# A change to a kernel

A Trainium2 kernel in Tile for eight cores. Each change is traced through the code before it is run; then its result is given, and at the end why.

## The inputs

From the reference program:

~~~python
D_MODEL = 2048
BATCH = 1
SEQ = 512
DEPTH = 1
DEC_BATCH = 1
DEC_SEQ = 1024
PAST_LEN = 128
HEAD_DIM = 64
N_HEADS_A = 16
N_KV_HEADS_A = 4
GROUP_A = N_HEADS_A // N_KV_HEADS_A
WINDOW = 128
BLOCK = 128
N_HEADS_B = 8
D_A = N_HEADS_A * HEAD_DIM
D_KV_A = N_KV_HEADS_A * HEAD_DIM
D_B = N_HEADS_B * 2 * HEAD_DIM
D_MIX = D_A + D_B
SPLIT_WIDTHS = [D_A, D_KV_A, D_KV_A, D_A, D_B, D_B, D_B, D_B]
D_IN_PROJ = sum(SPLIT_WIDTHS)
SPLIT_POINTS = [int(c) for c in np.cumsum(SPLIT_WIDTHS)[:-1]]
NUM_BUCKETS = 32
MAX_DISTANCE = 128
EPS = 1e-6
kernel_name = "hymba_swa_sink_diffattn_t5bias_encoder"
_drawn_inputs = setup_float32
def setup_float32(seed: int = 0) -> dict:
    key = jax.random.key(0)
    ks = jax.random.split(key, 13)
    f32 = jnp.float32
    return {
        "x_prompt": jax.random.normal(ks[0], (BATCH, SEQ, D_MODEL), f32),
        "x_sample": jax.random.normal(ks[1], (DEC_BATCH, DEC_SEQ, D_MODEL), f32),
        "norm_g": 1.0 + 0.05 * jax.random.normal(ks[2], (DEPTH, D_MODEL), f32),
        "w_in": jax.random.normal(ks[3], (DEPTH, D_MODEL, D_IN_PROJ), f32) * D_MODEL ** -0.5,
        "w_out": jax.random.normal(ks[4], (DEPTH, D_MIX, D_MODEL), f32) * D_MIX ** -0.5,
        "sink": 0.5 * jax.random.normal(ks[5], (DEPTH, N_HEADS_A), f32),
        "lambda_q1": 0.1 * jax.random.normal(ks[6], (DEPTH, HEAD_DIM), f32),
        "lambda_k1": 0.1 * jax.random.normal(ks[7], (DEPTH, HEAD_DIM), f32),
        "lambda_q2": 0.1 * jax.random.normal(ks[8], (DEPTH, HEAD_DIM), f32),
        "lambda_k2": 0.1 * jax.random.normal(ks[9], (DEPTH, HEAD_DIM), f32),
        "subln_g": 1.0 + 0.05 * jax.random.normal(ks[10], (DEPTH, 2 * HEAD_DIM), f32),
        "rel_bias": 0.1 * jax.random.normal(ks[11], (NUM_BUCKETS, N_HEADS_A + N_HEADS_B), f32),
        "final_g": 1.0 + 0.05 * jax.random.normal(ks[12], (D_MODEL,), f32),
    }
def setup_float32(seed=0):
    import zlib
    import numpy as np
    out = dict(_drawn_inputs(seed))
    spreads = {}
    factors = {'sink': 8.0, 'lambda_q1': 6.483, 'lambda_k2': 8.0, 'subln_g': 3.083}
    for name, (base, spread) in spreads.items():
        noise = np.random.default_rng([zlib.crc32(name.encode()), seed]).standard_normal(out[name].shape)
        drawn = base * np.exp(spread * noise) if base else spread * noise
        out[name] = __import__('jax').numpy.asarray(drawn.astype(out[name].dtype))
    for name, factor in factors.items():
        out[name] = (out[name] * factor).astype(out[name].dtype)
    return out
def setup_inputs():
    return {k: jnp.asarray(v).astype(jnp.bfloat16) for k, v in setup_float32(0).items()}
~~~

## The kernel

This version passes the check below.

~~~python
import numpy as np
import ml_dtypes
from concourse import bass, mybir
from concourse.libnrt import PhysicalAddress, get_dma_mask_from_physical, logical_to_physical_core_id
BF = mybir.dt.bfloat16
F32 = mybir.dt.float32
ACTF = mybir.ActivationFunctionType
OP = mybir.AluOpType
AX = mybir.AxisListType
GROUPS = [list(range(8))]
D = 2048
EPS = 1e-6
KB_ = 1024
def input_shard_spec():
    return {}
def _bucket(rel):
    n = abs(rel)
    if n < 8:
        b = n
    else:
        b = 15
        for lo, hi, v in ((8, 12, 8), (12, 16, 9), (16, 23, 10), (23, 32, 11), (32, 46, 12), (46, 64, 13), (64, 91, 14)):
            if lo <= n < hi:
                b = v
    return b + (16 if rel > 0 else 0)
def _consts():
    oh = np.zeros((32, 512), np.float32)
    mask = np.ones((3, 512), np.float32)
    for i in range(511):
        rel = 255 - i
        oh[_bucket(rel), i] = 1.0
        if abs(rel) > 128:
            mask[0:2, i] = 0.0
    ident = np.eye(128, dtype=np.float32)
    anti = ident[::-1].copy()
    pair = (np.arange(128)[:, None] % 32 == np.arange(128)[None, :] % 32).astype(np.float32) / D
    bf = ml_dtypes.bfloat16
    return oh.astype(bf), mask, ident.astype(bf), anti.astype(bf), pair
def kernel(tc, ins, outs):
    nc = tc.nc
    oh_np, mask_np, ident_np, anti_np, pair_np = _consts()
    c_oh = nc.inline_tensor(oh_np, name="c_oh")
    c_mask = nc.inline_tensor(mask_np, name="c_mask")
    c_id = nc.inline_tensor(ident_np, name="c_id")
    c_anti = nc.inline_tensor(anti_np, name="c_anti")
    c_pair = nc.inline_tensor(pair_np, name="c_pair")
    w_in = ins["w_in"][0]
    w_out = ins["w_out"][0]
    xs = ins["x_sample"][0]
    xp = ins["x_prompt"][0]
    u_dram = nc.dram_tensor("u_scratch", [3, 512], BF)
    pidS = nc.sync.partition_id()
    pidP = nc.gpsimd.partition_id()
    with (
        tc.sbuf_pool(name="map", bufs=1) as mp,
        tc.sbuf_pool(name="keep", bufs=1) as kp,
        tc.sbuf_pool(name="work", bufs=2) as wk,
        tc.psum_pool(name="psum", bufs=1) as ps,
    ):
        def mtile(shape, dt, name, off):
            return mp.tile(shape, dt, name=name, offset=off)
        xT = [mtile([128, 8, 8, 128], BF, f"xT{b}", b * 16 * KB_) for b in range(3)]
        Wt = mtile([128, 16, 384], BF, "Wt", 48 * KB_)
        Wg = mtile([128, 16, 512], BF, "Wg", 60 * KB_)
        xown = [mtile([128, 2, 1024], BF, f"xown{b}", (112 + 4 * b) * KB_) for b in range(3)]
        mine = [mtile([128, 8, 128], BF, f"mine{b}", (106 + 2 * b) * KB_) for b in range(3)]
        WO_OFF = [0, 4, 8, 12, 116, 120, 124, 16, 20, 24, 28, 48, 52, 56, 32, 36]
        xsrc = [xs[0:512], xs[512:1024], xp]
        par = pidS % 2
        def load_x(b):
            rows = bass.ds((pidS // 2) * 128, 128)
            nc.sync.dma_start(out=xown[b][:, 0, :], in_=xsrc[b][rows, bass.ds(par * 1024, 1024)])
            nc.sync.dma_start(out=xown[b][:, 1, :], in_=xsrc[b][rows, bass.ds((1 - par) * 1024, 1024)])
        load_x(0)
        ident = kp.tile([128, 128], BF, name="ident")
        nc.scalar.dma_start(out=ident[:], in_=c_id[:, :])
        grow = kp.tile([8, 128], BF, name="grow")
        nc.sync.dma_start(out=grow[:], in_=ins["norm_g"][0].rearrange("(k p) -> k p", p=128)[bass.ds(par * 8, 8), :])
        w_k = w_in.rearrange("(k p) c -> p k c", p=128)
        def load_w(kg):
            sl = slice(kg * 4, kg * 4 + 4)
            o = []
            own = lambda c0: bass.ds(pidS * 128 + c0, 128)
            prs = lambda c0: bass.ds((pidS // 2) * 64 + c0, 64)
            for dst, src in ((Wt[:, sl, 0:128], own(2560)), (Wt[:, sl, 128:256], own(3584)), (Wt[:, sl, 256:384], own(0)),
                             (Wg[:, sl, 0:64], prs(1024)), (Wg[:, sl, 64:128], prs(1280)), (Wg[:, sl, 128:256], own(1536)),
                             (Wg[:, sl, 256:384], own(4608)), (Wg[:, sl, 384:512], own(5632))):
                o.append(nc.sync.dma_start(out=dst, in_=w_k[:, sl, src]))
            return o
        rb = kp.tile([32, 3], BF, name="rb")
        nc.sync.dma_start(out=rb[:, 0:2], in_=ins["rel_bias"][:, bass.ds(pidS * 2, 2)])
        nc.sync.dma_start(out=rb[:, 2:3], in_=ins["rel_bias"][:, bass.ds(pidS + 16, 1)])
        load_w(0)
        w_after = load_w(2)
        oh = kp.tile([32, 512], BF, name="oh")
        nc.scalar.dma_start(out=oh[:], in_=c_oh[:, :])
        mask = kp.tile([3, 512], F32, name="mask")
        nc.scalar.dma_start(out=mask[:], in_=c_mask[:, :])
        anti = kp.tile([128, 128], BF, name="anti")
        nc.scalar.dma_start(out=anti[:], in_=c_anti[:, :])
        load_x(1)
        load_w(1)
        load_x(2)
        load_w(3)
        bcon = kp.tile([128, 4], BF, name="bcon")
        nc.sync.dma_start(out=bcon[:, 0:1], in_=ins["rel_bias"][15:16, bass.ds(pidS + 16, 1)].partition_broadcast(128))
        nc.sync.dma_start(out=bcon[:, 1:2], in_=ins["rel_bias"][31:32, bass.ds(pidS + 16, 1)].partition_broadcast(128))
        nc.sync.dma_start(out=bcon[:, 2:4], in_=ins["sink"][0:1, bass.ds(pidS * 2, 2)].partition_broadcast(128))
        lam4 = kp.tile([128, 4, 64], BF, name="lam4")
        for i, n in enumerate(("lambda_q1", "lambda_k1", "lambda_q2", "lambda_k2")):
            nc.sync.dma_start(out=lam4[:, i, :], in_=ins[n][0:1, :].partition_broadcast(128))
        subr = kp.tile([128, 128], BF, name="subr")
        nc.sync.dma_start(out=subr[:], in_=ins["subln_g"][0:1, :].partition_broadcast(128))
        pair = kp.tile([128, 128], F32, name="pair")
        nc.sync.dma_start(out=pair[:], in_=c_pair[:, :])
        neghalf = kp.tile([128, 1], F32, name="neghalf")
        nc.vector.memset(neghalf[:], -0.5)
        obs = [kp.tile([128, 129], F32, name=f"ob{i}") for i in range(3)]
        for i in range(3):
            nc.vector.memset(obs[i][:, 128:129], (128 * EPS) ** 0.5)
        gT = kp.tile([128, 8], F32, name="gT")
        pg = ps.tile([128, 8], BF, name="pg", tag="tp")
        nc.tensor.transpose(pg[:], grow[:], ident[0:8, 0:8])
        nc.vector.tensor_copy(gT[:], pg[:])
        mas = [kp.tile([128, 8, 2, 32], BF, name=f"ma{u}") for u in range(6)]
        cm1 = tc.collective(replica_groups=GROUPS, shared_outs=[t[:] for t in xT] + [t[:] for t in mas[:3]], sems=9)
        cc1 = cm1.__enter__()
        def prep(b):
            x2 = xown[b]
            junk = mtile([128, 1024], BF, f"junkA{b}", 124 * KB_)
            junk2 = mtile([128, 1024], BF, f"junkB{b}", 126 * KB_)
            ss = wk.tile([128, 2], F32, name=f"ss{b}", tag="ssx")
            nc.scalar.activation(junk[:], x2[:, 1, :], ACTF.Square, scale=D ** -0.5, accum_out=ss[:, 0:1])
            nc.vector.tensor_tensor_reduce(out=junk2[:], in0=x2[:, 0, :], in1=x2[:, 0, :], scale=1.0 / D, scalar=0.0,
                                           op0=OP.mult, op1=OP.add, accum_out=ss[:, 1:2])
            ms = wk.tile([128, 1], F32, name=f"ms{b}", tag="msx")
            nc.vector.tensor_scalar(ms[:], ss[:, 0:1], ss[:, 1:2], EPS, OP.add, OP.add)
            rr = wk.tile([128, 1], F32, name=f"rr{b}", tag="rrx")
            nc.gpsimd.tensor_tensor(rr[:], ms[:], neghalf[:], OP.pow)
            nc.vector.tensor_scalar(x2[:, 0, :], x2[:, 0, :], rr[:], None, OP.mult)
            for q in range(2):
                pt = ps.tile([128, 4, 128], BF, name=f"pt{b}{q}", tag="st" if b == 0 else "tp", bufs=2 if b == 0 else 1)
                for k in range(4):
                    kk = 4 * q + k
                    nc.tensor.transpose(pt[:, k, :], x2[:, 0, kk * 128:kk * 128 + 128], ident[:])
                ev = nc.vector.tensor_tensor(mine[b][:, 4 * q:4 * q + 4, :], pt[:],
                                             gT[:, 4 * q:4 * q + 4].unsqueeze(2).broadcast_to([128, 4, 128]), OP.mult)
                if b == 0 and q == 1:
                    for d in w_after:
                        tc.add_manual_dep(d.ins, ev.ins.name, mybir.DependencyInfo(mybir.DependencyClass.Sync, mybir.DependencyReason.DATA),
                                          reason="weights behind the first gather")
            incs = []
            for q in range(2):
                sl = slice(4 * q, 4 * q + 4)
                incs.append(cc1.remote_dma_broadcast_einops(xT[b][:, :, sl, :], mine[b][:, sl, :], remote_sem=cc1.sems[2 * b + q],
                                                            repeat="R p k f -> S p R k f"))
            for q in range(2):
                sl = slice(4 * q, 4 * q + 4)
                cc1.wait_inc(cc1.sems[2 * b + q], incs[q], acquire=[xT[b][:, :, sl, :]])
        prep(0)
        E = kp.tile([128, 3, 384], BF, name="E")
        Hk = kp.tile([128, 3, 384], BF, name="Hk")
        def u_table():
            pu = ps.tile([3, 512], F32, name="pu", tag="tp")
            nc.tensor.matmul(pu[:], lhsT=rb[:], rhs=oh[:], start=True, stop=True)
            uf = kp.tile([3, 512], F32, name="uf")
            nc.scalar.activation(uf[:], pu[:], ACTF.Exp)
            ub = kp.tile([3, 512], BF, name="ub")
            nc.vector.tensor_tensor(ub[:], uf[:], mask[:], OP.mult)
            nc.scalar.dma_start(out=u_dram[:, :], in_=ub[:])
            for h in range(3):
                base = u_dram[h:h + 1, 0:384]
                src = bass.AP(tensor=base.tensor, offset=base.offset, ap=[[1, 128], [1, 384]])
                nc.scalar.dma_start(out=Hk[:, h, :], in_=src)
        def e_tables():
            for h in range(3):
                pe = ps.tile([128, 384], F32, name=f"pe{h}", tag="tp")
                nc.tensor.matmul(pe[:], lhsT=anti[:], rhs=Hk[:, h, :], start=True, stop=True)
                nc.vector.tensor_copy(E[:, h, :], pe[:])
        bconf = kp.tile([128, 2], F32, name="bconf")
        nc.vector.tensor_copy(bconf[:], bcon[:, 0:2])
        es4 = kp.tile([128, 4], F32, name="es4")
        nc.vector.memset(es4[:], 0.0)
        nc.scalar.activation(es4[:, 0:2], bcon[:, 2:4], ACTF.Exp)
        lj = kp.tile([128, 64], F32, name="lj")
        ls = kp.tile([128, 2], F32, name="ls")
        for i in range(2):
            nc.vector.tensor_tensor_reduce(out=lj[:], in0=lam4[:, 2 * i, :], in1=lam4[:, 2 * i + 1, :], scale=1.0, scalar=0.0,
                                           op0=OP.mult, op1=OP.add, accum_out=ls[:, i:i + 1])
        nc.scalar.activation(ls[:], ls[:], ACTF.Exp)
        mul4 = kp.tile([128, 4], F32, name="mul4")
        nc.vector.memset(mul4[:, 0:2], 0.5)
        nc.vector.memset(mul4[:, 2:3], 1.0)
        nc.vector.tensor_tensor(mul4[:, 3:4], ls[:, 1:2], ls[:, 0:1], OP.subtract)
        nc.vector.tensor_scalar(mul4[:, 3:4], mul4[:, 3:4], -0.2, None, OP.add)
        sub4 = kp.tile([128, 128], BF, name="sub4")
        nc.vector.tensor_scalar(sub4[:], subr[:], 0.4, None, OP.mult)
        SEQ = [(0, 1024), (1024, 512)]
        qA = kp.tile([128, 1536], BF, name="qA")
        qB = kp.tile([128, 1536], BF, name="qB")
        kB = kp.tile([128, 1536], BF, name="kB")
        kA = kp.tile([128, 1536], BF, name="kA")
        vv = kp.tile([128, 12, 194], BF, name="vv")
        g2 = kp.tile([128, 12, 256], BF, name="g2")
        nc.gpsimd.memset(vv[:, :, 64:65], 1.0)
        nc.gpsimd.memset(vv[:, :, 193:194], 1.0)
        SLOT = {"qB": 0, "kB": 128, "qA": 256}
        QK = {"qA": qA, "qB": qB, "kB": kB}
        KORD = [0, 1, 2, 3, 8, 9, 10, 11, 4, 5, 6, 7, 12, 13, 14, 15]
        def mm_T(acc, b, nm, k):
            nc.tensor.matmul(acc, lhsT=Wt[:, k, SLOT[nm]:SLOT[nm] + 128], rhs=xT[b][:, k // 8:8:2, k % 8, :], start=(k == KORD[0]), stop=(k == KORD[-1]))
        def mm_tok(acc, b, i, k):
            nc.tensor.matmul(acc, lhsT=xT[b][:, 2 * i + k // 8, k % 8, :], rhs=Wg[:, k, :], start=(k == KORD[0]), stop=(k == KORD[-1]))
        def ev_T(acc, b, nm):
            nc.scalar.copy(QK[nm][:, b * 512:b * 512 + 512], acc)
        def ev_tok(acc, b, i):
            t = b * 4 + i
            th = wk.tile([128, 2, 128], F32, name=f"th{t}", tag="th")
            gsrc = acc[:, 0:512].rearrange("p (s c) -> p s c", s=2)[:, :, 128:256]
            nc.scalar.activation(th[:], gsrc, ACTF.Tanh, scale=0.5)
            nc.vector.scalar_tensor_tensor(g2[:, t, :].rearrange("p (s c) -> p s c", s=2), th[:], 1.0, gsrc, OP.add, OP.mult)
            nc.gpsimd.tensor_tensor(g2[:, t, 128:256], g2[:, t, 128:256], sub4[:], OP.mult)
            kd = wk.tile([128, 2, 64], BF, name=f"kd{t}", tag="kd", bufs=4)
            nc.vector.tensor_copy(kd[:], acc[:, 0:64].unsqueeze(1).broadcast_to([128, 2, 64]))
            nc.vector.tensor_copy(vv[:, t, 0:64], acc[:, 64:128])
            nc.vector.tensor_copy(vv[:, t, 65:193], acc[:, 256:384])
            KD[t] = kd
        KD = {}
        def tr_k(t):
            kd = KD[t]
            pk = ps.tile([128, 128], BF, name=f"pk{t}", tag="tp")
            nc.tensor.transpose(pk[:], kd[:].rearrange("p a d -> p (a d)"), ident[:])
            nc.vector.tensor_copy(kA[:, t * 128:t * 128 + 128], pk[:])
        PB = {}
        PBOFF = [76, 80, 84, 88, 92, 96, 100, 112]
        def b_scores(s, kb, q0):
            t0, n = SEQ[s]
            nb = n // 128
            if q0 == 0:
                if s == 1:
                    PB[s, kb] = mtile([128, 2, 512], BF, f"PBp{kb}", (104 + 2 * kb) * KB_)
                else:
                    PB[s, kb] = mtile([128, 2, 1024], BF, f"PBs{kb}", PBOFF[kb] * KB_)
            pb = PB[s, kb]
            if True:
                st = ps.tile([128, 2, 512], F32, name=f"stB{s}{kb}{q0}", tag="st", bufs=2)
                for c in range(2):
                    nc.tensor.matmul(st[:, c, :], lhsT=kB[64 * c:64 * c + 64, t0 + kb * 128:t0 + kb * 128 + 128],
                                     rhs=qB[64 * c:64 * c + 64, t0 + q0:t0 + q0 + 512], start=True, stop=True)
                a, z = q0 // 128, q0 // 128 + 4
                segs = [(a, min(z, kb - 1), bconf[:, 1:2]), (max(a, kb - 1), min(z, kb + 2), None), (max(a, kb + 2), z, bconf[:, 0:1])]
                for lo, hi, bias in segs:
                    if lo >= hi:
                        continue
                    o = pb[:, :, lo * 128:hi * 128]
                    i_ = st[:, :, lo * 128 - q0:hi * 128 - q0]
                    if bias is None:
                        nc.scalar.activation(o, i_, ACTF.Exp, scale=0.125)
                        j0 = (lo - kb + 1) * 128
                        w = (hi - lo) * 128
                        nc.vector.tensor_tensor(o, o, E[:, 2:3, j0:j0 + w].broadcast_to([128, 2, w]), OP.mult)
                    else:
                        nc.scalar.activation(o, i_, ACTF.Exp, scale=0.125, bias=bias)
        PA = {}
        def a_scores(s, kb):
            t0, n = SEQ[s]
            nb = n // 128
            lo, hi = max(0, kb - 1), min(nb, kb + 2)
            w = (hi - lo) * 128
            j0 = (lo - kb + 1) * 128
            st = ps.tile([128, 2, 512], F32, name=f"stA{s}{kb}", tag="st", bufs=2)
            for h in range(2):
                nc.tensor.matmul(st[:, h, 0:w], lhsT=kA[64 * h:64 * h + 64, t0 + kb * 128:t0 + kb * 128 + 128],
                                 rhs=qA[64 * h:64 * h + 64, t0 + lo * 128:t0 + hi * 128], start=True, stop=True)
            pa = wk.tile([128, 2, 384], BF, name=f"PA{s}{kb}", tag="PA", bufs=5)
            PA[s, kb] = (pa, lo)
            nc.scalar.activation(pa[:, :, 0:w], st[:, :, 0:w], ACTF.Exp, scale=0.125)
            nc.vector.tensor_tensor(pa[:, :, 0:w], pa[:, :, 0:w], E[:, 0:2, j0:j0 + w], OP.mult)
        def new_mT(u):
            return wk.tile([128, 8, 2, 32], BF, name=f"mT{u}", tag="mT", bufs=3)
        MX = {}
        def pv_block(s, qb, tag="pv"):
            t0, n = SEQ[s]
            nb = n // 128
            t = t0 // 128 + qb
            nbuf = 1 if tag == "pv" else 2
            pv = ps.tile([128, 512], F32, name=f"pv{t}", tag=tag, bufs=nbuf)
            kbs = list(range(max(0, qb - 1), min(nb, qb + 2)))
            for h in range(2):
                for kb in kbs:
                    pa, lo = PA[s, kb]
                    j = (qb - lo) * 128
                    nc.tensor.matmul(pv[:, 129 * h:129 * h + 65], lhsT=pa[:, h, j:j + 128], rhs=vv[:, t0 // 128 + kb, 0:65],
                                     start=(kb == kbs[0]), stop=(kb == kbs[-1]))
            for c in range(2):
                for kb in range(nb):
                    nc.tensor.matmul(pv[:, 194 + 129 * c:323 + 129 * c], lhsT=PB[s, kb][:, c, qb * 128:qb * 128 + 128],
                                     rhs=vv[:, t0 // 128 + kb, 65:194], start=(kb == 0), stop=(kb == nb - 1))
            rc = wk.tile([128, 4], F32, name=f"rc{t}", tag="rc", bufs=4)
            nc.vector.tensor_tensor(rc[:], pv[:, 64:452:129], es4[:], OP.add)
            nc.vector.reciprocal(rc[:], rc[:])
            nc.vector.tensor_tensor(rc[:], rc[:], mul4[:], OP.mult)
            t1 = wk.tile([128, 128], F32, name=f"t1{t}", tag="t1")
            nc.scalar.activation(t1[:], pv[:, 194:322], ACTF.Copy, scale=rc[:, 2:3])
            ob = obs[t % 3]
            nc.vector.scalar_tensor_tensor(ob[:, 0:128], pv[:, 323:451], rc[:, 3:4], t1[:], OP.mult, OP.add)
            mx = wk.tile([128, 256], BF, name=f"mx{t}", tag="mx")
            for h in range(2):
                nc.vector.scalar_tensor_tensor(mx[:, 64 * h:64 * h + 64], pv[:, 129 * h:129 * h + 64], rc[:, h:h + 1],
                                               g2[:, t, 64 * h:64 * h + 64], OP.mult, OP.mult)
            oj = wk.tile([128, 129], BF, name=f"oj{t}", tag="oj")
            sB = wk.tile([128, 1], F32, name=f"sB{t}", tag="sB", bufs=4)
            nc.scalar.activation(oj[:], ob[:], ACTF.Square, scale=128 ** -0.5, accum_out=sB[:])
            rB = wk.tile([128, 1], F32, name=f"rB{t}", tag="rB", bufs=4)
            nc.gpsimd.tensor_tensor(rB[:], sB[:], neghalf[:], OP.pow)
            nc.vector.scalar_tensor_tensor(mx[:, 128:256], ob[:, 0:128], rB[:], g2[:, t, 128:256], OP.mult, OP.mult)
            MX[t] = mx
        def tr_m(t, mT):
            mx = MX[t]
            pm = ps.tile([128, 2, 128], BF, name=f"pm{t}", tag="tp")
            for a in range(2):
                nc.tensor.transpose(pm[:, a, :], mx[:, 128 * a:128 * a + 128], ident[:])
            qi = t % 2
            nc.vector.tensor_copy(mT[:, 4 * qi:4 * qi + 4, :, :].rearrange("p s a t -> p a s t"),
                                  pm[:].rearrange("p a (s t) -> p a s t", s=4))
        def a2a(u, mT):
            cc, sem = (cc1, 6 + u) if u < 3 else (CC2[0], 3 + u)
            inc = cc.remote_dma_broadcast_einops(mas[u][:], mT[:], remote_sem=cc.sems[sem], rearrange="R p S a t -> S p R a t")
            cc.wait_inc(cc.sems[sem], inc, acquire=[mas[u][:]])
        CC2 = []
        accs = []
        accs.append(ps.tile([128, 512], F32, name="ip0", tag="mm", bufs=2))
        accs.append(ps.tile([128, 512], F32, name="ip1", tag="mm", bufs=2))
        s0 = ps.tile([128, 2, 512], F32, name="ip2", tag="st", bufs=2)
        s1 = ps.tile([128, 2, 512], F32, name="ip3", tag="st", bufs=2)
        a6 = ps.tile([128, 512], F32, name="ip6", tag="pv")
        views = [accs[0][:], accs[1][:], s0[:, 0, :], s0[:, 1, :], s1[:, 0, :], s1[:, 1, :], a6[:]]
        for j, k in enumerate(KORD):
            for i, nm in enumerate(("qB", "kB", "qA")):
                mm_T(views[i], 0, nm, k)
            for i in range(4):
                mm_tok(views[3 + i], 0, i, k)
            if j == 1:
                u_table()
            if j == 6:
                e_tables()
            if j == 7:
                prep(1)
            if j == 12:
                prep(2)
        for i, nm in enumerate(("qB", "kB", "qA")):
            ev_T(views[i], 0, nm)
        for i in range(4):
            ev_tok(views[3 + i], 0, i)
        w_ok = w_out.rearrange("(k p) c -> p k c", p=128)
        WO = {}
        def load_wo(lo, hi):
            t = mtile([128, hi - lo, 2048], BF, f"wo{lo}", WO_OFF[lo] * KB_)
            nc.sync.dma_start(out=t[:], in_=w_ok[:, lo:hi, :])
            for kc in range(lo, hi):
                WO[kc] = t[:, kc - lo, :]
        def groups(b):
            out = []
            def half(box, mk, one, fin, hf):
                def go():
                    if hf == 0:
                        box.append(mk())
                    for k in KORD[8 * hf:8 * hf + 8]:
                        one(box[0][:], k)
                    if hf == 1:
                        fin(box[0][:])
                return go
            for nm in ("kB", "qB", "qA"):
                box = []
                mk = lambda nm=nm: ps.tile([128, 512], F32, name=f"ac{nm}{b}", tag="mm", bufs=2)
                for hf in range(2):
                    out.append(half(box, mk, lambda a, k, nm=nm: mm_T(a, b, nm, k), lambda a, nm=nm: ev_T(a, b, nm), hf))
            for i in range(4):
                box = []
                mk = lambda i=i: ps.tile([128, 512], F32, name=f"at{b}{i}", tag="mm", bufs=2)
                for hf in range(2):
                    out.append(half(box, mk, lambda a, k, i=i: mm_tok(a, b, i, k), lambda a, i=i: ev_tok(a, b, i), hf))
            return out
        def run(groups_, fills):
            for i, g in enumerate(groups_):
                g()
                for f in fills.get(i, ()):
                    f()
        B = lambda s, kb, q0=0: (lambda: b_scores(s, kb, q0))
        A = lambda s, kb: (lambda: a_scores(s, kb))
        TK = lambda t: (lambda: tr_k(t))
        run(groups(1), {
            0: [TK(0)],
            1: [TK(1), B(0, 0)],
            2: [TK(2), B(0, 1)],
            3: [TK(3), B(0, 2)],
            4: [B(0, 3)],
            5: [A(0, 0), B(0, 0, 512)],
            6: [A(0, 1), B(0, 1, 512)],
            7: [B(0, 2, 512), A(0, 2)],
            8: [TK(4), B(0, 3, 512)],
            9: [B(0, 4), A(0, 3)],
            10: [TK(5), B(0, 4, 512), B(0, 5)],
            11: [B(0, 5, 512), A(0, 4)],
            12: [TK(6), B(0, 6), B(0, 6, 512)],
            13: [A(0, 5), B(0, 7), B(0, 7, 512)],
        })
        load_wo(0, 2)
        load_wo(2, 4)
        load_wo(4, 7)
        load_wo(7, 9)
        load_wo(9, 11)
        def out_consts():
            for j in range(4):
                hs = slice(32 * j, 32 * j + 32)
                cs = slice(512 * j, 512 * j + 512)
                nc.sync.dma_start(out=fgb[hs, :], in_=ins["final_g"][cs].unsqueeze(0).partition_broadcast(32))
                nc.sync.dma_start(out=xres[hs, 0:4, :], in_=xs.rearrange("(u t) c -> t u c", u=4)[bass.ds(pidS * 32, 32), :, cs])
                nc.sync.dma_start(out=xres[hs, 4:6, :], in_=xp.rearrange("(u t) c -> t u c", u=2)[bass.ds(pidS * 32, 32), :, cs])
        mTs = [new_mT(u) for u in range(6)]
        fgb = kp.tile([128, 512], BF, name="fgb")
        xres = kp.tile([128, 6, 512], BF, name="xres")
        PV = lambda s, qb, tag="pv": (lambda: pv_block(s, qb, tag))
        TM = lambda t, mT: (lambda: tr_m(t, mT))
        def SEND(b, mT):
            return lambda: a2a(b, mT)
        run(groups(2), {
            0: [TK(7), A(0, 6), PV(0, 0)],
            1: [A(0, 7)],
            2: [TM(0, mTs[0]), PV(0, 1)],
            3: [PV(0, 2)],
            4: [TM(1, mTs[0]), SEND(0, mTs[0])],
            5: [TM(2, mTs[1]), PV(0, 3), lambda: load_wo(11, 14)],
            6: [B(1, 0), PV(0, 4)],
            7: [TM(3, mTs[1]), SEND(1, mTs[1]), B(1, 1)],
            8: [TM(4, mTs[2]), PV(0, 5), TK(8)],
            9: [A(1, 0), B(1, 2)],
            10: [TM(5, mTs[2]), SEND(2, mTs[2]), PV(0, 6), TK(9)],
            11: [B(1, 3), A(1, 1)],
            12: [TM(6, mTs[3]), PV(0, 7), TK(10)],
            13: [A(1, 2)],
        })
        out_consts()
        load_wo(14, 15)
        load_wo(15, 16)
        YOFF = [40, 60, 68, 76, 84, 92]
        YA = [mtile([128, 8, 512], BF, f"yall{u}", YOFF[u] * KB_) for u in range(6)]
        PY = {}
        def op_part(u, lo, hi):
            if lo == 0:
                PY[u] = ps.tile([128, 512], F32, name=f"py{u}", tag="mm", bufs=2)
            py, ma = PY[u], mas[u]
            for kc in range(lo, hi):
                a, r = kc // 8, kc % 8
                for j in range(4):
                    nc.tensor.matmul(py[32 * j:32 * j + 32, :], lhsT=ma[:, r, a, :], rhs=WO[kc][:, j * 512:j * 512 + 512],
                                     start=(kc == 0), stop=(kc == 15), tile_position=(0, 32 * j))
        FIN = {}
        def op_fin(u):
            py = PY[u]
            z = wk.tile([128, 512], F32, name=f"z{u}", tag="z")
            zj = wk.tile([128, 512], BF, name=f"zj{u}", tag="zj")
            zs = wk.tile([128, 1], F32, name=f"zs{u}", tag="zs")
            nc.vector.tensor_tensor(z[:], py[:], xres[:, u, :], OP.add)
            nc.scalar.activation(zj[:], z[:], ACTF.Square, accum_out=zs[:])
            FIN[u] = (z, zs)
        def op_out(u):
            z, zs = FIN[u]
            pz = ps.tile([128, 1], F32, name=f"pz{u}", tag="tp")
            nc.tensor.matmul(pz[:], lhsT=pair[:], rhs=zs[:], start=True, stop=True)
            zr = wk.tile([128, 1], F32, name=f"zr{u}", tag="zr")
            zm = wk.tile([128, 1], F32, name=f"zm{u}", tag="zm")
            nc.vector.tensor_scalar(zm[:], pz[:], EPS, None, OP.add)
            nc.gpsimd.tensor_tensor(zr[:], zm[:], neghalf[:], OP.pow)
            y = wk.tile([128, 512], BF, name=f"y{u}", tag="y")
            nc.vector.scalar_tensor_tensor(y[:], z[:], zr[:], fgb[:], OP.mult, OP.mult)
            yall = YA[u]
            cc = CC2[0]
            o = outs[1][0][u * 256:u * 256 + 256] if u < 4 else outs[0][0][(u - 4) * 256:(u - 4) * 256 + 256]
            if True:
                for arm in tc.SwitchCoreId([mybir.EngineType.Pool, mybir.EngineType.SP], n=256):
                    rank = arm.logical % 8
                    node = arm.node_id_4 & 1
                    first = arm.logical % 128 - rank
                    phys = [logical_to_physical_core_id(first + r, node, trn_type="TRN2") for r in range(8)]
                    to = PhysicalAddress.from_phys(phys[0])
                    cc.remote_dma(yall[:, rank, :], y[:], remote_sem=cc.sems[u], pid=to.pnc, routing_id=to.rid,
                                  dma_engine_mask=get_dma_mask_from_physical(phys[rank], phys[0]))
                    if rank == 0:
                        total = sum(bin(get_dma_mask_from_physical(p, phys[0])).count("1") for p in phys)
                        cc.wait_inc(cc.sems[u], total, acquire=[yall[:]])
                        for j in range(4):
                            nc.sync.dma_start(out=o.rearrange("(r t) c -> t r c", t=32)[:, :, j * 512:j * 512 + 512], in_=yall[32 * j:32 * j + 32, :, :])
        cm1.__exit__(None, None, None)
        cm2 = tc.collective(replica_groups=GROUPS, shared_outs=[t[:] for t in YA] + [t[:] for t in mas[3:]], sems=9)
        CC2.append(cm2.__enter__())
        OP_ = lambda u, lo: (lambda: op_part(u, lo, lo + 4))
        FI = lambda u: (lambda: op_fin(u))
        OU = lambda u: (lambda: op_out(u))
        run([OP_(u, lo) for u in range(4) for lo in (0, 4, 8, 12)], {
            0: [TM(7, mTs[3]), SEND(3, mTs[3]), TK(11), A(1, 3)],
            1: [PV(1, 0)],
            2: [PV(1, 1)],
            3: [TM(8, mTs[4]), PV(1, 2), FI(0)],
            4: [TM(9, mTs[4]), SEND(4, mTs[4]), PV(1, 3)],
            5: [TM(10, mTs[5]), OU(0)],
            6: [TM(11, mTs[5]), SEND(5, mTs[5])],
            7: [FI(1)],
            8: [OU(1)],
            11: [FI(2)],
            12: [OU(2)],
            15: [FI(3)],
        })
        op_part(4, 0, 4)
        op_out(3)
        op_part(4, 4, 16)
        op_fin(4)
        op_part(5, 0, 4)
        op_out(4)
        op_part(5, 4, 16)
        op_fin(5)
        op_out(5)
        cm2.__exit__(None, None, None)
~~~

## The check

Each version is built for the chip and then run in the instruction-level simulator with its race detector on. The run must end, and the outputs must be finite and agree with the reference within bounds. A version can fail by a data race, a semaphore race, a deadlock, NaN or inf, wrong values, a read of memory that it has not written, or a refusal by the build. The simulator fills memory that was never written with NaN and refuses most reads of bytes that still belong to an earlier tile. Tile gives a tile its slot at its first write; tiles of one tag take their slots in the order in which the code first writes them, while other ready work may be reordered; a deadlock over slots is found when the kernel is built.

## Change 1, to the kernel above

~~~diff
--- before.py
+++ after.py
@@ -56,6 +56,7 @@
         tc.sbuf_pool(name="keep", bufs=1) as kp,
         tc.sbuf_pool(name="work", bufs=2) as wk,
         tc.psum_pool(name="psum", bufs=1) as ps,
+        tc.manual_schedule(engines={mybir.EngineType.PE, mybir.EngineType.Pool}),
     ):
         def mtile(shape, dt, name, off):
             return mp.tile(shape, dt, name=name, offset=off)
@@ -342,7 +343,7 @@
                 mm_tok(views[3 + i], 0, i, k)
             if j == 1:
                 u_table()
-            if j == 6:
+            if j == 13:
                 e_tables()
             if j == 7:
                 prep(1)
~~~

### Trace

1. Hunks, in order.
 - Hunk 1 enters `tc.manual_schedule(engines={mybir.EngineType.PE, mybir.EngineType.Pool})` around the whole body. It touches the issue order of all TensorE and GpSimd instructions, and through that every slot of the PSUM tags `st`, `tp`, `mm`, `pv` and the SBUF tags that TensorE reads.
 - Hunk 2 moves `e_tables()` from j == 6 to j == 13. It touches `E`, `Hk` and three `pe` tiles of tag `tp` (one slot).

2. Meaning of hunk 1. No printed line defines the call. Its name and argument say that TensorE and GpSimd keep the written order while the other engines are still scheduled. The following steps rest on that reading. In the kernel before the change, TensorE work that was ready could pass TensorE work that waited for a slot.

3. Hunk 2: is `E` written before its first read? `e_tables` now runs after `prep(2)` at j == 12. Its readers are `b_scores` and `a_scores`, the first being `B(0, 0)` in fill 1 of `run(groups(1), ...)`, after the loop. `Hk` is loaded by `u_table()` at j == 1. Tag `tp` is now first written in the order pg, pu, four tiles of prep(1) and prep(2), pe0..pe2, pk0. Each tile is evacuated by ACT or VectorE without needing a later TensorE instruction. The move closes.

4. First trips of TensorE in order. prep(0) transposes into `st` slots, then `s0`, `s1` take them. All seven accumulators are evacuated by `ev_T` and `ev_tok`, which need no later matmul. `TK(0)` needs `KD[0]`, set in `ev_tok` already. `B(0, 0, 512)` in fill 5 needs qB of block 1, finished by group 3. No wait points forwards here.

5. Does any slot wait point forwards later? Tag `PA` has `bufs=5`, and its tiles are first written by ACT in `nc.scalar.activation(pa[:, :, 0:w], st[:, :, 0:w], ACTF.Exp, scale=0.125)`. The order is A(0,0) fill 5, A(0,1) fill 6, A(0,2) fill 7, A(0,3) fill 9, A(0,4) fill 11: five slots taken. A(0,5) in fill 13 is the sixth and needs a slot back.

6. Who frees the first `PA` slot? `pv_block` reads kbs `range(max(0, qb - 1), min(nb, qb + 2))`. PA(0,0) is read by qb = 0 and qb = 1, so it is held until `PV(0, 1)`, in fill 2 of `run(groups(2), ...)`. PA(0,1) is held until qb = 2, later still. `PV(0, 0)` in fill 0 therefore frees no slot.

7. The `st` slots meanwhile (`bufs=2`). stA05 is written by TensorE in fill 13 and cannot be read out, since its Exp has no `PA` slot. B(0,7) and B(0,7,512) follow and can use the other slot in turn, because ACT is not in the manual set and their Exp goes to the fixed tile PBs7. Then groups(2) fill 0: `A(0, 6)` writes stA06 into that second slot, and its Exp waits behind PA05 for tag `PA`. Both `st` slots are now held.

8. Next in written TensorE order: `PV(0, 0)`, which needs no `st`; group 1; then fill 1, `A(0, 7)`. Its matmul needs an `st` slot, so it waits for the Exp of A(0,5). That Exp waits for PA(0,0) to be released, which waits for the TensorE matmuls of `PV(0, 1)`, written in fill 2, after A(0,7). With TensorE in written order the cycle is closed: A(0,7) → Exp A05 → PV(0,1) → A(0,7). Freely ordered, PV(0,1) could pass A(0,7), which is how the earlier kernel escapes.

9. Could ACT or VectorE reordering break it? The first writes of one tag keep code order, and no sixth `PA` slot exists. Neither engine can free PA(0,0), whose remaining readers are matmuls. The cycle stays.

10. Remaining: GpSimd in order. `rr`, `rB`, `zr` and the g2 multiplies depend on earlier work, and each core's sends are written ahead of its matching waits, so no second cycle is seen. Which engine carries `wait_inc` is not printed.

11. Weighing. Hunk 2 is harmless. Hunk 1 closes a slot cycle between tags `st` and `PA` on every schedule that keeps TensorE's written order, and a deadlock over slots is met while the kernel is built, before any value exists. The forecast is a deadlock, resting on the reading of step 2.

Verdict before the run: it deadlocks (chance of passing: 10 in 100).

### Result

The version deadlocked.

~~~text
concourse.bass_interp.DeadlockException: Deadlock detected!
Tile wo11_1042 (needed by I-1043, InstDMACopy from kernel.py::360) is waiting for a slot of tag 'offset=49152 bytes=12288 bufs=1 align_bytes=32' of pool 'map' (bufs=1); all of that tag's slots are held by Wt_115.
Tile wo14_1385 (needed by I-1386, InstDMACopy from kernel.py::360) is waiting for a slot of tag 'offset=32768 bytes=4096 bufs=1 align_bytes=32' of pool 'map' (bufs=1); live tiles on the bytes of that tag's free slots: xT2_114.
Tile wo15_1387 (needed by I-1388, InstDMACopy from kernel.py::360) is waiting for a slot of tag 'offset=36864 bytes=4096 bufs=1 align_bytes=32' of pool 'map' (bufs=1); live tiles on the bytes of that tag's free slots: xT2_114.
Tile PA05_773 (needed by I-774, InstActivation from kernel.py::278) is waiting for a slot of tag 'PA' of pool 'work' (bufs=5); all of that tag's slots are held by PA00_581, PA01_600, PA02_630, PA03_677, PA04_728.
Tile stA07_869 (needed by I-870, InstMatmult from kernel.py::274) is waiting for a slot of tag 'st' of pool 'psum' (bufs=2); all of that tag's slots are held by stA05_770, stA06_817.
If the tiles on a line above must be live at the same time, raise bufs= for their tag or give some of them another tag.
If tiles on the same bytes must be live at the same time, give one of them other bytes, for example with offset= or a larger ring window.
Core 0, ins I-775, InstTensorTensor from kernel.py::279 deadlocked waiting for instruction I-774, InstActivation from kernel.py::278 to complete in instruction I-775
Core 0, ins I-821, InstActivation from kernel.py::278 deadlocked waiting for instruction I-774, InstActivation from kernel.py::278 to start in instruction I-821
Core 0, ins I-822, InstTensorTensor from kernel.py::279 deadlocked waiting for instruction I-821, InstActivation from kernel.py::278 to complete in instruction I-822
[cut]
~~~

## Trying a fix

Steps 5 to 8 found this. PA05_773 lacks a slot while PA00_581 to PA04_728 hold all five; stA07_869 lacks one while stA05_770 and stA06_817 hold both. The wo lines follow from it. Freeing PA00 with PV(0, 1) ahead of A(0, 7) breaks the cycle without more SBUF.

~~~diff
--- before.py
+++ after.py
@@ -428,6 +428,6 @@
         run(groups(2), {
             0: [TK(7), A(0, 6), PV(0, 0)],
-            1: [A(0, 7)],
-            2: [TM(0, mTs[0]), PV(0, 1)],
+            1: [PV(0, 1), A(0, 7)],
+            2: [TM(0, mTs[0])],
             3: [PV(0, 2)],
             4: [TM(1, mTs[0]), SEND(0, mTs[0])],
~~~

PV(0, 1) needs only PA00 to PA02 and frees PA00, so Exp A05 frees stA05 for A(0, 7). PV(0, 2) and PV(0, 3) then free slots for Exp A06 and A07 before B(1, 0) and B(1, 1) need st. A(1, 0) to A(1, 3) follow PV(0, 4) to PV(0, 7). The two mx slots hold mx0 and mx1 until TM(0), before PV(0, 2). SBUF is unchanged; the open risk is GpSimd's fixed order around the collectives. Chance of passing: 80 in 100.

The patched version passed the check.

The run confirms that the patch cures the slot cycle in the check, with both hunks kept; it was not run on a chip. Neither hunk was tested alone. "PV(0, 1) needs only PA00 to PA02" is false beyond tag `PA`: it also reads `PB[s, kb]` for all eight kb, and `vv`. The patch gives up writing the matmuls of A(0, 7) ahead of PV(0, 1). Another place to mend might be `bufs=5` of `PA`.

## Why change 1 failed

The rule that decides is that a tile waits until a slot of its tag is released; it comes from the message. Under `tc.manual_schedule`, TensorE work that would release a slot cannot overtake a matmul written before it that waits. That reading of the call rests on its name and argument, and the message fits it. Before the change the same `bufs=5` sufficed because ready TensorE work could overtake, so `PV(0, 1)` likely went ahead of `A(0, 7)`.

On a chip. The build stops while the instructions are being ordered, so no program exists and nothing reaches a chip.

The trace in hindsight. Step 8 decided it, and steps 5 to 7, on which it rests, hold.

Step 2 rested on the name of an unprinted call; the printed slot waits fit that reading. Step 3, that moving `e_tables` is harmless, is borne out for the patched version, which keeps j == 13 and passes, though together with hunk 1. Step 10 left open which engine carries `wait_inc`: by default it executes nothing and holds no engine, and this core's later accesses to the `acquire=` buffers wait.

To carry over. When an engine is fixed to written order, walk each tag that its instructions wait on, directly or through another tag or engine. Check that those of its own instructions that must run before the slot is free are written before the one that waits for it.
